# A change to a kernel

A Trainium2 kernel in Tile for eight cores. Each change is traced through the code before it is run; then its result is given, and at the end why.

## The inputs

From the reference program:

~~~python
D_MODEL = 1024
BATCH = 1
SEQ = 256
DEPTH = 1
HEAD_DIM = 64
N_HEADS_DSA = (D_MODEL // 2) // HEAD_DIM
N_HEADS_MOBA = (D_MODEL // 2) // HEAD_DIM
W_DSA = N_HEADS_DSA * HEAD_DIM
W_MOBA = N_HEADS_MOBA * HEAD_DIM
N_IDX_HEADS = 4
IDX_DIM = 64
DSA_TOPK = 256
MOBA_BLOCK = 256
MOBA_TOPK = 3
D_FF = ((8 * D_MODEL // 3 + 255) // 256) * 256
D_PLE = 256
ROPE_THETA = 10000.0
EPS = 1e-6
DSA_Q_BLOCK = 128
MOBA_Q_BLOCK = 16
IN_SPLITS = (W_DSA, HEAD_DIM, HEAD_DIM, N_IDX_HEADS * IDX_DIM, IDX_DIM, N_IDX_HEADS,
             W_MOBA, W_MOBA, W_MOBA)
N_IN = sum(IN_SPLITS)
kernel_name = "hymba_dsa_moba_hybrid_layer"
_drawn_inputs = setup_float32
def setup_float32(seed: int = 0) -> dict:
    key = jax.random.key(0)
    ks = jax.random.split(key, 16)
    f32 = jnp.float32
    nrm = lambda k, shape, fan_in: jax.random.normal(k, shape, f32) * (fan_in ** -0.5)
    gain = lambda k, n: 1.0 + 0.02 * jax.random.normal(k, (DEPTH, n), f32)
    return {
        "x": jax.random.normal(ks[0], (BATCH, SEQ, D_MODEL), f32),
        "p": jax.random.normal(ks[1], (DEPTH, BATCH, SEQ, D_PLE), f32),
        "g_attn": gain(ks[2], D_MODEL),
        "w_in": nrm(ks[3], (DEPTH, D_MODEL, N_IN), D_MODEL),
        "g_idx_k": gain(ks[4], IDX_DIM),
        "w_out": nrm(ks[5], (DEPTH, W_DSA + W_MOBA, D_MODEL), W_DSA + W_MOBA),
        "g_ffn": gain(ks[6], D_MODEL),
        "w_gate": nrm(ks[7], (DEPTH, D_MODEL, D_FF), D_MODEL),
        "w_up": nrm(ks[8], (DEPTH, D_MODEL, D_FF), D_MODEL),
        "w_down": nrm(ks[9], (DEPTH, D_FF, D_MODEL), D_FF),
        "g_ple": gain(ks[10], D_MODEL),
        "w_ple_gate": nrm(ks[11], (DEPTH, D_MODEL, D_MODEL), D_MODEL),
        "w_ple_proj": nrm(ks[12], (DEPTH, D_PLE, D_MODEL), D_PLE),
        "g_final": 1.0 + 0.02 * jax.random.normal(ks[13], (D_MODEL,), f32),
    }
def setup_float32(seed=0):
    import zlib
    import numpy as np
    out = dict(_drawn_inputs(seed))
    spreads = {}
    factors = {'g_attn': 2.886, 'g_idx_k': 4.099, 'g_ffn': 4.084, 'g_ple': 8.0, 'g_final': 2.734}
    for name, (base, spread) in spreads.items():
        noise = np.random.default_rng([zlib.crc32(name.encode()), seed]).standard_normal(out[name].shape)
        drawn = base * np.exp(spread * noise) if base else spread * noise
        out[name] = __import__('jax').numpy.asarray(drawn.astype(out[name].dtype))
    for name, factor in factors.items():
        out[name] = (out[name] * factor).astype(out[name].dtype)
    return out
def setup_inputs():
    return {k: jnp.asarray(v).astype(jnp.bfloat16) for k, v in setup_float32(0).items()}
~~~

## The kernel

This version passes the check below.

~~~python
import ml_dtypes
import numpy as np
import concourse.bass as bass
from concourse import mybir
BF = mybir.dt.bfloat16
F32 = mybir.dt.float32
ACTF = mybir.ActivationFunctionType
ALU = mybir.AluOpType
AX = mybir.AxisListType
W8 = ("core_a", "core_b", "hbm")
GROUPS = [list(range(8))]
EPS = 1e-6
NEG = -1.0e30
MARK = -3.0e38
def input_shard_spec():
    return {
        "w_gate": (None, None, W8),
        "w_up": (None, None, W8),
        "w_down": (None, W8, None),
        "p": (None, None, W8, None),
    }
def dchunk(c):
    return 2 * (c % 4) + c // 4
def _tables():
    half = 32
    inv = 10000.0 ** (-np.arange(half, dtype=np.float64) / half)
    ang = np.arange(256, dtype=np.float64)[:, None] * inv[None, :]
    cos, sin = np.cos(ang), np.sin(ang)
    cs = np.concatenate([cos, cos, -sin, sin], axis=1).astype(np.float32)
    rows = cs.reshape(2, 128, 128).transpose(1, 0, 2).copy()
    own = np.zeros((8, 4, 32, 128), np.float32)
    oc = np.zeros((8, 4, 32, 256), ml_dtypes.bfloat16)
    t = np.arange(256)
    causal = np.where(t[None, :] <= t[:, None], 0.0, NEG).astype(np.float32)
    for r in range(8):
        own[r] = cs[None, 32 * r:32 * r + 32]
        oc[r] = causal[None, 32 * r:32 * r + 32].astype(ml_dtypes.bfloat16)
    grp = (np.arange(128)[:, None] % 32 == np.arange(128)[None, :] % 32).astype(np.float32)
    e4 = (np.arange(4)[:, None] == np.arange(128)[None, :] // 32).astype(np.float32).astype(ml_dtypes.bfloat16)
    return rows.reshape(128, 256), own.reshape(1024, 128), oc.reshape(1024, 256), grp, e4
class Exchange:
    def __init__(self, tc, dsts, name):
        self.dsts = dsts
        self.block = tc.collective(replica_groups=GROUPS, shared_outs=dsts, sems=len(dsts), stream=name)
        self.cc = self.block.__enter__()
    def send(self, i, src, **pattern):
        cc = self.cc
        inc = cc.remote_dma_broadcast_einops(self.dsts[i], src, remote_sem=cc.sems[i], **pattern)
        cc.wait_inc(cc.sems[i], inc, acquire=[self.dsts[i]])
    def close(self):
        self.block.__exit__(None, None, None)
def kernel(tc, ins, outs):
    nc = tc.nc
    ET = mybir.EngineType
    with tc.manual_schedule(engines={ET.PE, ET.DVE, ET.Activation, ET.Pool, ET.SP}):
        _body(tc, ins, outs)
def _body(tc, ins, outs):
    nc = tc.nc
    V, S, P, T = nc.vector, nc.scalar, nc.gpsimd, nc.tensor
    t_rows, t_own, t_oc, t_grp, t_e4 = _tables()
    d_rows = nc.inline_tensor(t_rows, name="tab_rows")
    d_own = nc.inline_tensor(t_own, name="tab_own")
    d_oc = nc.inline_tensor(t_oc, name="tab_oc")
    d_grp = nc.inline_tensor(t_grp, name="tab_grp")
    d_e4 = nc.inline_tensor(t_e4, name="tab_e4")
    SYNC = mybir.DependencyInfo(mybir.DependencyClass.Sync, mybir.DependencyReason.DATA)
    with tc.sbuf_pool(name="sb", bufs=1) as sb, tc.psum_pool(name="ps", bufs=7) as pp, \
            tc.psum_pool(name="pw", bufs=1) as pw:
        def st(shape, dt, name):
            return sb.tile(shape, dt, name=name)
        def bank(shape, dt, name):
            return pp.tile(shape, dt, name=name, tag="bank")
        dma, adma = nc.sync.dma_start, nc.scalar.dma_start
        wr = ins["w_in"][0].rearrange("(k p) n -> p k n", p=128)
        x = st([128, 2, 1024], BF, "x")
        wk = st([128, 8, 68], BF, "wk")
        gT24 = st([24, 128], BF, "gT24")
        w1 = st([128, 8, 256], BF, "w1")
        rtab = st([128, 2, 128], F32, "rtab")
        gik = st([128, 64], BF, "gik")
        grp = st([128, 128], F32, "grp")
        xq = st([128, 256], BF, "xq")
        own = st([128, 128], F32, "own")
        ocaus = st([128, 256], BF, "ocaus")
        adma(out=gT24[0:8], in_=ins["g_attn"][0].rearrange("(k p) -> k p", p=128))
        dma(out=wk[:], in_=wr[:, :, 896:964])
        dma(out=x[:, 0], in_=ins["x"][0, 0:128, :])
        adma(out=x[:, 1], in_=ins["x"][0, 128:256, :])
        adma(out=rtab[:], in_=d_rows[:, :].rearrange("p (i c) -> p i c", i=2))
        pid = nc.sync.partition_id()
        dma(out=xq[:], in_=ins["x"][0, bass.ds(pid * 32, 32), :].rearrange("t (q n) -> q t n", q=4))
        dma(out=gik[:], in_=ins["g_idx_k"][:, :].to_broadcast((128, 64)))
        dma(out=w1[:], in_=wr[:, :, 640:896])
        dma(out=own[:], in_=d_own[bass.ds(pid * 128, 128), :])
        wq = st([128, 8, 128], BF, "wq")
        wkb = st([128, 8, 128], BF, "wkb")
        wv = st([128, 8, 128], BF, "wv")
        dma(out=wkb[:, :, 64:128], in_=wr[:, :, 512:576])
        dma(out=wkb[:, :, 0:64], in_=wr[:, :, bass.ds(pid * 64 + 1476, 64)])
        dma(out=ocaus[:], in_=d_oc[bass.ds(pid * 128, 128), :])
        dma(out=grp[:], in_=d_grp[:, :])
        dma(out=wq[:, :, 64:128], in_=wr[:, :, bass.ds(pid * 64, 64)])
        dma(out=wq[:, :, 0:64], in_=wr[:, :, bass.ds(pid * 64 + 964, 64)])
        dma(out=wv[:, :, 0:64], in_=wr[:, :, 576:640])
        dma(out=wv[:, :, 64:128], in_=wr[:, :, bass.ds(pid * 64 + 1988, 64)])
        dma(out=gT24[8:16], in_=ins["g_ffn"][0].rearrange("(k p) -> k p", p=128))
        dma(out=gT24[16:24], in_=ins["g_ple"][0].rearrange("(k p) -> k p", p=128))
        wo = st([128, 8, 1024], BF, "wo")
        wg = st([128, 8, 352], BF, "wg")
        wu = st([128, 8, 352], BF, "wu")
        wd = st([128, 3, 1024], BF, "wd")
        wpp = st([128, 2, 1024], BF, "wpp")
        wpg = st([128, 8, 1024], BF, "wpg")
        e4 = st([4, 128], BF, "e4")
        gfin = st([4, 256], BF, "gfin")
        pown = st([32, 256], BF, "pown")
        wov = ins["w_out"][0].rearrange("(a h d) n -> a d h n", a=2, d=64)
        wgv = ins["w_gate"][0].rearrange("(k p) n -> p k n", p=128)
        wuv = ins["w_up"][0].rearrange("(k p) n -> p k n", p=128)
        wpv = ins["w_ple_gate"][0].rearrange("(k p) n -> p k n", p=128)
        hist = []
        def bulk(out, in_, after=None):
            i = dma(out=out, in_=in_)
            n = 3 if len(hist) < 5 else 5
            if len(hist) >= n:
                tc.add_manual_dep(i.ins, hist[-n].ins.name, SYNC, reason="bulk load throttle")
            if after is not None:
                tc.add_manual_dep(i.ins, after.ins.name, SYNC, reason="bulk load start")
            hist.append(i)
        for hf in range(2):
            for a in (1, 0):
                bulk(wo[64 * (1 - a):64 * (1 - a) + 64, 4 * hf:4 * hf + 4], wov[a, :, 4 * hf:4 * hf + 4])
        dma(out=e4[:], in_=d_e4[:, :])
        dma(out=gfin[:], in_=ins["g_final"].rearrange("(q n) -> q n", q=4))
        dma(out=pown[:], in_=ins["p"][0, 0])
        bulk(wpp[:, 0], ins["w_ple_proj"][0, 0:128, :])
        wz = st([128, 512], BF, "wz")
        V.memset(wz[:], 0.0)
        ident = st([128, 128], BF, "ident")
        P.memset(ident[:], 0.0)
        P.affine_select(out=ident[:], in_=ident[:], pattern=[[-1, 128]], compare_op=ALU.not_equal,
                        fill=1.0, base=0, channel_multiplier=1)
        idf = st([128, 128], F32, "idf")
        P.memset(idf[:], 0.0)
        P.affine_select(out=idf[:], in_=idf[:], pattern=[[-1, 128]], compare_op=ALU.not_equal,
                        fill=1.0, base=0, channel_multiplier=1)
        idn = st([128, 128], F32, "idn")
        P.memset(idn[:], 0.0)
        P.affine_select(out=idn[:], in_=idn[:], pattern=[[-1, 128]], compare_op=ALU.not_equal,
                        fill=-1.0, base=0, channel_multiplier=1)
        mhalf = st([128, 4], F32, "mhalf")
        P.memset(mhalf[:], -0.5)
        phalf = st([128, 1], F32, "phalf")
        P.memset(phalf[:], 0.5)
        onef = st([128, 128], F32, "onef")
        P.memset(onef[:], 1.0)
        ones = st([128, 1], BF, "ones")
        P.memset(ones[:], 1.0)
        caus = st([128, 2, 256], BF, "caus")
        P.memset(caus[:], 0.0)
        for i in range(2):
            P.affine_select(out=caus[:, i], in_=caus[:, i], pattern=[[-1, 256]], compare_op=ALU.is_ge,
                            fill=NEG, base=128 * i, channel_multiplier=1)
        wps = pw.tile([128, 512], F32, name="wps")
        def warm(n, w=512):
            for _ in range(n):
                T.matmul(wps[:, 0:w], wz[:, 0:128], wz[:, 0:w], start=True, stop=True)
        warm(5)
        gps = bank([128, 8], BF, "gps")
        T.transpose(gps[:], gT24[0:8], ident[0:8, 0:8])
        warm(2)
        gT = st([128, 24], F32, "gT")
        V.tensor_copy(out=gT[:, 0:8], in_=gps[:])
        wkf = st([128, 8, 64], F32, "wkf")
        wkh = st([128, 8, 64], BF, "wkh")
        wkl = st([128, 8, 64], BF, "wkl")
        gbc = gT[:, 0:8].unsqueeze(2).to_broadcast((128, 8, 64))
        P.tensor_tensor(out=wkf[:], in0=wk[:, :, 0:64], in1=gbc, op=ALU.mult)
        V.tensor_tensor(out=wkh[:], in0=wk[:, :, 0:64], in1=gbc, op=ALU.mult)
        P.tensor_tensor(out=wkl[:], in0=wkf[:], in1=wkh[:], op=ALU.subtract)
        xR = st([128, 8, 256], BF, "xR")
        tps = {}
        for i in range(2):
            for hf in range(2):
                tp = bank([128, 4, 128], BF, "tp")
                tps[i, hf] = tp
                for k in range(4):
                    kx = 4 * hf + k
                    T.transpose(tp[:, k], x[:, i, 128 * kx:128 * kx + 128], ident[:])
        def evac_x(i, hf, eng):
            o = xR[:, 4 * hf:4 * hf + 4, 128 * i:128 * i + 128]
            if eng is V:
                V.tensor_copy(out=o, in_=tps[i, hf][:])
            else:
                S.activation(out=o, in_=tps[i, hf][:], func=ACTF.Copy)
        junk = st([128, 1024], F32, "junk")
        junk2 = st([128, 1024], F32, "junk2")
        ms = st([128, 3], F32, "ms")
        V.tensor_tensor_reduce(out=junk[:, 0:512], in0=x[:, 0, 0:512], in1=x[:, 0, 0:512], scale=1.0 / 1024.0, scalar=0.0,
                               op0=ALU.mult, op1=ALU.add, accum_out=ms[:, 2:3])
        S.activation(out=junk[:, 512:1024], in_=x[:, 0, 512:1024], func=ACTF.Square, scale=1.0 / 32.0, accum_out=ms[:, 0:1])
        S.activation(out=junk2[:], in_=x[:, 1], func=ACTF.Square, scale=1.0 / 32.0, accum_out=ms[:, 1:2])
        evac_x(0, 0, V)
        evac_x(0, 1, V)
        evac_x(1, 0, V)
        evac_x(1, 1, S)
        gtab = st([128, 2, 192], F32, "gtab")
        for i in range(2):
            P.tensor_tensor(out=gtab[:, i, 0:64], in0=rtab[:, i, 0:64], in1=gik[:], op=ALU.mult)
            P.tensor_tensor(out=gtab[:, i, 64:96], in0=rtab[:, i, 64:96], in1=gik[:, 32:64], op=ALU.mult)
            P.tensor_tensor(out=gtab[:, i, 96:128], in0=rtab[:, i, 96:128], in1=gik[:, 0:32], op=ALU.mult)
        P.tensor_tensor(out=gtab[:, :, 128:192], in0=gtab[:, :, 0:64], in1=gtab[:, :, 64:128], op=ALU.add)
        tpo = bank([128, 2, 128], BF, "tpo")
        xTf = st([128, 8, 32], F32, "xTf")
        xTo = st([128, 8, 32], BF, "xTo")
        xTl = st([128, 8, 32], BF, "xTl")
        def gain(lo):
            return gT[:, lo:lo + 8].rearrange("p (q h) -> p h q", h=2).unsqueeze(3).to_broadcast((128, 2, 4, 32))
        kip = bank([128, 2, 64], F32, "kip")
        def kip_mm(i):
            for j, w_ in enumerate((wkh, wkl)):
                for k in range(8):
                    T.matmul(kip[:, i], xR[:, k, 128 * i:128 * i + 128], w_[:, k],
                             start=(k == 0 and j == 0), stop=(k == 7 and j == 1))
        for hf in range(2):
            T.transpose(tpo[:, hf], xq[:, 128 * hf:128 * hf + 128], ident[:])
        kip_mm(0)
        kip_mm(1)
        bst = st([128, 2, 6], F32, "bst")
        mv = st([128, 2, 2], F32, "mv")
        me = st([128, 4], F32, "me")
        em = st([128, 2], F32, "em")
        rs4 = st([128, 4], F32, "rs4")
        ka_ = st([128, 2, 64], F32, "ka_")
        kb_ = st([128, 2, 64], F32, "kb_")
        kz = st([128, 2, 64], F32, "kz")
        kc = st([128, 2, 64], F32, "kc")
        V.tensor_tensor(out=xTf[:].rearrange("p (h q) t -> p h q t", h=2),
                        in0=tpo[:].rearrange("p h (q t) -> p h q t", q=4), in1=gain(0), op=ALU.mult)
        V.tensor_scalar(out=me[:, 0:1], in0=ms[:, 0:1], scalar1=ms[:, 2:3], scalar2=EPS, op0=ALU.add, op1=ALU.add)
        V.tensor_scalar(out=me[:, 1:2], in0=ms[:, 1:2], scalar1=EPS, scalar2=None, op0=ALU.add)
        V.tensor_copy(out=xTo[:], in_=xTf[:])
        V.tensor_scalar(out=em[:], in0=me[:, 0:2], scalar1=EPS, scalar2=None, op0=ALU.mult)
        V.tensor_tensor(out=xTl[:], in0=xTf[:], in1=xTo[:], op=ALU.subtract)
        for i in range(2):
            V.bn_stats(out=bst[:, i], in_=kip[:, i])
        for i in range(2):
            V.bn_aggr(out=mv[:, i], in_=bst[:, i])
        V.tensor_tensor(out=kb_[:, :, 0:32], in0=kip[:, :, 32:64], in1=gtab[:, :, 64:96], op=ALU.mult)
        V.tensor_tensor(out=me[:, 2:4], in0=mv[:, :, 1], in1=em[:], op=ALU.add)
        V.tensor_tensor(out=ka_[:], in0=kip[:], in1=gtab[:, :, 0:64], op=ALU.mult)
        V.tensor_tensor(out=kb_[:, :, 32:64], in0=kip[:, :, 0:32], in1=gtab[:, :, 96:128], op=ALU.mult)
        qip = bank([128, 64], F32, "qip")
        wip = bank([128, 1], F32, "wip")
        for ps_, wf in ((qip, lambda d, h: w1[:, d, 64 * h:64 + 64 * h]),
                        (wip, lambda d, h: wk[:, d, 64 + h:65 + h])):
            for k in range(8):
                for j, xs in enumerate((xTo, xTl)):
                    for h in range(4):
                        T.matmul(ps_[32 * h:32 * h + 32, :], xs[:, k], wf(dchunk(k), h),
                                 start=(k == 0 and j == 0), stop=(k == 7 and j == 1), tile_position=(0, 32 * h))
        xT = st([128, 8, 256], BF, "xT")
        def gained_x(k, eng):
            if eng is S:
                S.activation(out=xT[:, k], in_=xR[:, k], func=ACTF.Copy, scale=gT[:, k:k + 1])
            else:
                eng.tensor_scalar(out=xT[:, k], in0=xR[:, k], scalar1=gT[:, k:k + 1], scalar2=None, op0=ALU.mult)
        rtd = st([128, 2, 2, 128], F32, "rtd")
        S.activation(out=rtd[:].rearrange("p i s (r c) -> p (i s) r c", r=2),
                     in_=rtab[:].rearrange("p i (s c) -> p (i s) c", s=2).unsqueeze(2).to_broadcast((128, 4, 2, 64)),
                     func=ACTF.Copy)
        gained_x(0, S)
        rst, krs = rs4[:, 0:2], rs4[:, 2:4]
        for i in range(2):
            P.tensor_tensor(out=krs[:, i:i + 1], in0=me[:, 2 + i:3 + i], in1=mhalf[:, 0:1], op=ALU.pow)
        P.tensor_tensor(out=rst, in0=me[:, 0:2], in1=mhalf[:, 0:2], op=ALU.pow)
        gm = st([128, 2, 64], F32, "gm")
        for i in range(2):
            S.activation(out=gm[:, i], in_=gtab[:, i, 128:192], func=ACTF.Copy, scale=mv[:, i, 0:1])
        qa_ = st([128, 64], F32, "qa_")
        qb_ = st([128, 64], F32, "qb_")
        qio = st([128, 64], F32, "qio")
        wis = st([128, 1], F32, "wis")
        V.tensor_tensor(out=qa_[:], in0=qip[:], in1=own[:, 0:64], op=ALU.mult)
        V.tensor_tensor(out=kz[:], in0=ka_[:], in1=kb_[:], op=ALU.add)
        V.tensor_tensor(out=qb_[:, 0:32], in0=qip[:, 32:64], in1=own[:, 64:96], op=ALU.mult)
        V.tensor_tensor(out=kc[:], in0=gm[:], in1=kz[:], op=ALU.subtract)
        V.tensor_tensor(out=qb_[:, 32:64], in0=qip[:, 0:32], in1=own[:, 96:128], op=ALU.mult)
        V.tensor_tensor(out=qio[:], in0=qa_[:], in1=qb_[:], op=ALU.add)
        dg = st([128, 2, 128], F32, "dg")
        drs = st([128, 2, 128], F32, "drs")
        for i in range(2):
            S.activation(out=dg[:, i], in_=idn[:], func=ACTF.Copy, scale=krs[:, i:i + 1])
        S.activation(out=wis[:], in_=wip[:], func=ACTF.Copy)
        for k in (6, 7):
            gained_x(k, P)
        def head_mm(ps_, w_, ks=range(8)):
            for k in ks:
                T.matmul(ps_[:], w_[:, k], xT[:, k], start=(k == 0), stop=(k == 7))
        tbp = bank([128, 2, 256], F32, "tbp")
        def tab_mm(i, ss):
            for s in ss:
                T.matmul(tbp[:, s, 128 * i:128 * i + 128], rtd[:, i, s], drs[:, i], start=True, stop=True)
        ssp = bank([128, 256], F32, "ssp")
        T.matmul(ssp[:], ident[:], ocaus[:], start=True, stop=False)
        itps = [bank([64, 128], F32, f"itp{i}") for i in range(2)]
        itq = bank([64, 128], F32, "itq")
        T.matmul(itps[0][:], kc[:, 0], dg[:, 0], start=True, stop=True)
        T.transpose(itq[:], qio[:], idf[:])
        T.matmul(itps[1][:], kc[:, 1], dg[:, 1], start=True, stop=True)
        kp, qp = (bank([128, 256], F32, n) for n in ("kp", "qp"))
        head_mm(kp, wkb, range(1))
        iT = st([64, 384], F32, "iT")
        def row_diag(i):
            S.activation(out=drs[:, i], in_=idf[:], func=ACTF.Copy, scale=rst[:, i:i + 1])
        S.activation(out=iT[:, 0:128], in_=itps[0][:], func=ACTF.Copy)
        V.tensor_copy(out=iT[:, 256:384], in_=itq[:])
        row_diag(0)
        S.activation(out=iT[:, 128:256], in_=itps[1][:], func=ACTF.Copy)
        row_diag(1)
        cs = st([128, 2, 256], F32, "cs")
        relw = st([128, 256], F32, "relw")
        HS = [slice(0, 128), slice(128, 256)]
        scps = [bank([128, 128], F32, f"scp{j}") for j in range(2)]
        for j, h in enumerate(HS):
            T.matmul(scps[j][:], iT[:, 256:384], iT[:, h], start=True, stop=True)
        tab_mm(0, (0,))
        gained_x(3, V)
        gained_x(4, V)
        gained_x(1, S)
        gained_x(2, S)
        gained_x(5, S)
        for j, h in enumerate(HS):
            V.tensor_scalar(out=relw[:, h], in0=scps[j][:], scalar1=0.0, scalar2=wis[:], op0=ALU.max, op1=ALU.mult)
        for j, h in enumerate(HS):
            T.matmul(ssp[:, h], grp[:], relw[:, h], start=False, stop=(j == 1))
        tab_mm(1, (0,))
        tab_mm(0, (1,))
        tab_mm(1, (1,))
        head_mm(kp, wkb, range(1, 8))
        head_mm(qp, wq)
        S.activation(out=cs[:], in_=tbp[:], func=ACTF.Copy)
        qaR = st([128, 2, 8, 32], BF, "qaR")
        yT = st([128, 8, 32], BF, "yT")
        ybR = yT[0:64]
        ex_qa = Exchange(tc, [qaR[64:128]], "qa")
        def rope(ps_, name):
            raw = st([128, 2, 256], F32, name + "raw")
            prd = st([128, 2, 256], BF, name + "prd")
            S.activation(out=raw[:, 0], in_=ps_[:], func=ACTF.Copy)
            P.tensor_tensor(out=prd[:, 0], in0=raw[:, 0], in1=cs[:, 0], op=ALU.mult)
            for c in range(4):
                lo = 32 * (c ^ 1)
                S.activation(out=raw[32 * c:32 * c + 32, 1], in_=ps_[lo:lo + 32], func=ACTF.Copy)
            last = P.tensor_tensor(out=prd[:, 1], in0=raw[:, 1], in1=cs[:, 1], op=ALU.mult)
            return prd, last
        K, _ = rope(kp, "k")
        Q, qlast = rope(qp, "q")
        for hf in range(4):
            bulk(wg[:, 2 * hf:2 * hf + 2], wgv[:, 2 * hf:2 * hf + 2], after=qlast if hf == 0 else None)
            bulk(wu[:, 2 * hf:2 * hf + 2], wuv[:, 2 * hf:2 * hf + 2])
        def logits(ps_, q_of, lo, n, start):
            for a in range(2):
                for b in range(2):
                    T.matmul(ps_[:, 0:n], q_of(a), K[lo:lo + 64, b, 0:n], start=(start and a + b == 0), stop=(a + b == 2))
        ex_qa.send(0, Q[64:128].rearrange("p s (S t) -> p s S t", S=8), rearrange="R p s S t -> S p s R t")
        ex_qa.close()
        ex_yb = Exchange(tc, [ybR], "yb")
        gps2 = bank([128, 24], BF, "gps2")
        T.transpose(gps2[:], gT24[:], ident[0:24, 0:24])
        S.activation(out=gT[:, 8:24], in_=gps2[:, 8:24], func=ACTF.Copy)
        vp = bank([128, 2, 128], F32, "vp")
        vab = st([128, 2, 128], BF, "vab")
        for i in range(2):
            for k in range(8):
                T.matmul(vp[:, i], xT[:, k, 128 * i:128 * i + 128], wv[:, k], start=(k == 0), stop=(k == 7))
        for i in range(2):
            S.activation(out=vab[:, i], in_=vp[:, i], func=ACTF.Copy, scale=rst[:, i:i + 1])
        warm(3)
        cur = [ssp]
        def topk_round(rd, between=None):
            m8 = st([128, 8], F32, f"m8_{rd}")
            V.max(out=m8[:], in_=cur[0][:])
            if between is not None:
                between()
            nxt = st([128, 256], F32, f"work{rd}")
            V.match_replace(out=nxt[:], in_to_replace=m8[:], in_values=cur[0][:], imm_value=MARK)
            cur[0] = nxt
        class Softmax:
            def __init__(self, lp, mask, n, name):
                self.lp, self.mask, self.n, self.name = lp, mask, n, name
            def max(self):
                self.nb = st([128, 1], F32, self.name + "nb")
                self.ml = st([128, self.n], F32, self.name + "l")
                V.tensor_tensor_reduce(out=self.ml[:], in0=self.lp, in1=self.mask, scale=-0.125, scalar=3.0e38,
                                       op0=ALU.add, op1=ALU.min, accum_out=self.nb[:])
            def exp(self):
                self.pr = st([128, self.n], BF, self.name + "p")
                self.sm = st([128, 1], F32, self.name + "s")
                self.ex = S.activation(out=self.pr[:], in_=self.ml[:], func=ACTF.Exp, scale=-1.0, bias=self.nb[:],
                             accum_out=self.sm[:])
            def recip(self):
                self.ri = st([128, 1], F32, self.name + "r")
                V.reciprocal(out=self.ri[:], in_=self.sm[:])
            def norm(self):
                self.pn = st([128, self.n], BF, self.name + "pn")
                V.tensor_scalar(out=self.pn[:], in0=self.pr[:], scalar1=self.ri[:], scalar2=None, op0=ALU.mult)
        mb = []
        for i in range(2):
            n = 128 * (i + 1)
            lp = bank([128, 256], F32, "lp")
            logits(lp, lambda a: Q[0:64, a, 128 * i:128 * i + 128], 0, n, True)
            mb.append(Softmax(lp[:, 0:n], caus[:, i, 0:n], n, f"mb{i}"))
        sbias = st([128, 256], BF, "sbias")
        dls = [bank([128, 256], F32, f"dl{e}") for e in range(2)]
        for e in range(2):
            T.matmul(dls[e][:], ident[:], ocaus[:], start=True, stop=False)
        ds = []
        for e in range(2):
            logits(dls[e], lambda a: qaR[64:128, a, 4 * e:4 * e + 4], 64, 256, False)
            ds.append(Softmax(dls[e][:], sbias[:], 256, f"ds{e}"))
        def mb_logits(i):
            mb[i].max()
            mb[i].exp()
        for rd in range(8):
            topk_round(rd, {6: lambda: mb_logits(0), 7: mb[0].recip}.get(rd))
            if rd == 6:
                mb_logits(1)
        mb[1].recip()
        V.tensor_scalar(out=sbias[:], in0=cur[0][:], scalar1=-2.0e38, scalar2=NEG, op0=ALU.is_gt, op1=ALU.mult)
        mb[0].norm()
        ds[0].max()
        mb[1].norm()
        ds[1].max()
        ds[0].exp()
        ds[1].exp()
        warm(3)
        ptp = bank([128, 3, 128], BF, "ptp")
        T.transpose(ptp[:, 0], mb[0].pn[:, 0:128], ident[:])
        T.transpose(ptp[:, 1], mb[1].pn[:, 0:128], ident[:])
        T.transpose(ptp[:, 2], mb[1].pn[:, 128:256], ident[:])
        ptp2 = bank([128, 2, 32], BF, "ptp2")
        for k in range(2):
            T.transpose(ptp2[:, k], pown[:, 128 * k:128 * k + 128], ident[0:32, 0:32])
        pTo = st([128, 2, 32], BF, "pTo")
        gfp = bank([128, 256], F32, "gfp")
        T.matmul(gfp[:], e4[:], gfin[:], start=True, stop=True)
        pT = st([128, 3, 128], BF, "pT")
        V.tensor_copy(out=pT[:], in_=ptp[:])
        ybp = bank([64, 256], F32, "ybp")
        ybs = st([64, 8, 32], BF, "ybs")
        dtps = [bank([128, 2, 128], BF, f"dtp{e}") for e in range(2)]
        dTs = [st([128, 2, 128], BF, f"dT{e}") for e in range(2)]
        yaps = [bank([128, 128], F32, f"yap{e}") for e in range(2)]
        def dsa_t(e):
            for s in range(2):
                T.transpose(dtps[e][:, s], ds[e].pn[:, 128 * s:128 * s + 128], ident[:])
        def dsa_v(e):
            for s in range(2):
                T.matmul(yaps[e][64:128], vab[:, s, 0:64], dTs[e][:, s], start=(s == 0), stop=(s == 1), tile_position=(0, 64))
        ds[0].recip()
        ds[0].norm()
        ds[1].recip()
        ds[1].norm()
        T.matmul(ybp[:], vab[:, 0, 64:128], pT[:, 0:2], start=True, stop=False)
        T.matmul(ybp[:, 128:256], vab[:, 1, 64:128], pT[:, 2], start=False, stop=True)
        ybi = S.activation(out=ybs[:], in_=ybp[:], func=ACTF.Copy)
        ex_yb.send(0, ybs[:], rearrange="R p S t -> S p R t")
        ex_yb.close()
        hpss = [bank([128, 128], F32, f"hps{hf}") for hf in range(2)]
        for hf in range(2):
            T.matmul(hpss[hf][:], ident[:], xq[:, 128 * hf:128 * hf + 128], start=True, stop=False)
        dsa_t(0)
        V.tensor_copy(out=dTs[0][:], in_=dtps[0][:])
        dsa_t(1)
        V.tensor_copy(out=dTs[1][:], in_=dtps[1][:])
        dsa_v(0)
        S.activation(out=yT[64:128, 0:4], in_=yaps[0][64:128], func=ACTF.Copy)
        S.activation(out=pTo[:], in_=ptp2[:], func=ACTF.Copy)
        gfb = st([128, 256], F32, "gfb")
        S.activation(out=gfb[:], in_=gfp[:], func=ACTF.Copy)
        dsa_v(1)
        V.tensor_copy(out=yT[64:128, 4:8], in_=yaps[1][64:128])
        bulk(wpp[:, 1], ins["w_ple_proj"][0, 128:256, :], after=ybi)
        bulk(wd[:, 0], ins["w_down"][0, 0:128, :])
        bulk(wd[0:96, 2], ins["w_down"][0, 256:352, :])
        FC = [(0, 1), (1, 1), (2, 2), (4, 2), (6, 2)]
        fA = [st([128, 8, 32 * n], BF, f"fA{i}") for i, (_, n) in enumerate(FC)]
        rA = st([128, 8, 32], F32, "rA")
        ex_f = Exchange(tc, [f[:] for f in fA] + [rA[:]], "f")
        hb = st([128, 256], BF, "hb")
        ftps = [bank([128, 128], BF, f"ftp{hf}") for hf in range(2)]
        jk1 = st([128, 256], F32, "jk1")
        mq1 = st([128, 2], F32, "mq1")
        fT = st([128, 8, 32], BF, "fT")
        g1 = gT[:, 8:16].rearrange("p (q h) -> p h q", h=2)
        for hf in range(2):
            sl = slice(128 * hf, 128 * hf + 128)
            for h in range(8):
                for q in range(4):
                    T.matmul(hpss[hf][32 * q:32 * q + 32, :], yT[:, h], wo[:, h, 256 * q + 128 * hf:256 * q + 128 * hf + 128],
                             start=False, stop=(h == 7), tile_position=(0, 32 * q))
            if hf == 0:
                V.tensor_copy(out=hb[:, sl], in_=hpss[hf][:])
            else:
                S.activation(out=hb[:, sl], in_=hpss[hf][:], func=ACTF.Copy)
            S.activation(out=jk1[:, sl], in_=hb[:, sl], func=ACTF.Square, scale=1.0 / 32.0, accum_out=mq1[:, hf:hf + 1])
        for hf in range(2):
            T.transpose(ftps[hf][:], hb[:, 128 * hf:128 * hf + 128], ident[:])
            for i, (c, n) in enumerate(FC):
                if c // 4 != hf:
                    continue
                q0 = c % 4
                V.tensor_tensor(out=fT[:, c:c + n], in0=ftps[hf][:, 32 * q0:32 * (q0 + n)].rearrange("p (q t) -> p q t", q=n),
                                in1=g1[:, hf, q0:q0 + n].unsqueeze(2).to_broadcast((128, n, 32)), op=ALU.mult)
                ex_f.send(i, fT[:, c:c + n].rearrange("p c t -> p (c t)"), repeat="R p f -> S p R f")
        gp1 = bank([128, 1], F32, "gp1")
        for hf in range(2):
            T.matmul(gp1[:], grp[:], mq1[:, hf:hf + 1], start=(hf == 0), stop=(hf == 1))
        ppp = bank([128, 256], F32, "ppp")
        for k in range(2):
            for q in range(4):
                T.matmul(ppp[32 * q:32 * q + 32, :], pTo[:, k], wpp[:, k, 256 * q:256 * q + 256],
                         start=(k == 0), stop=(k == 1), tile_position=(0, 32 * q))
        pps = st([128, 256], F32, "pps")
        S.activation(out=pps[:], in_=ppp[:], func=ACTF.Copy, scale=0.5)
        me1 = st([128, 1], F32, "me1")
        mei = V.tensor_scalar(out=me1[:], in0=gp1[:], scalar1=EPS, scalar2=None, op0=ALU.add)
        r1 = st([128, 1], F32, "r1")
        P.tensor_tensor(out=r1[:], in0=me1[:], in1=mhalf[:, 0:1], op=ALU.pow)
        s1 = st([128, 1], F32, "s1")
        P.tensor_tensor(out=s1[:], in0=me1[:], in1=phalf[:], op=ALU.pow)
        rdg = st([128, 32], F32, "rdg")
        V.tensor_scalar(out=rdg[:], in0=grp[:, 0:32], scalar1=r1[:], scalar2=0.25, op0=ALU.mult, op1=ALU.mult)
        DB = [(0, 1), (2, 3), (4, 5), (6,), (7,)]
        rv = [st([128, 2, 128 * len(cs_)], BF, f"rv{i}") for i, cs_ in enumerate(DB)]
        sel = st([128, 16], BF, "sel")
        with nc.allow_low_precision("ones and zeros"):
            V.tensor_reduce(out=sel[:], in_=ident[:].rearrange("p (R t) -> p t R", R=8), axis=mybir.AxisListType.X, op=ALU.add)
        fv = [f[:].rearrange("p R (c t) -> p c R t", c=n)[:, j] for f, (_, n) in zip(fA, FC) for j in range(n)]
        rall = rA[:].rearrange("p R t -> p (R t)")
        act = st([128, 3, 2, 8, 16], BF, "act")
        def actv(p, mi, t):
            return act[p, mi].rearrange("p u S t -> p S u t")[:, t.start // 32:t.stop // 32]
        def rows(x):
            return x.rearrange("p (S u t) -> p S u t", u=2, t=16)
        ALL = slice(0, 256)
        MT = [(0, 128), (128, 128), (256, 96)]
        pgs = [None] * 3
        pus = [None] * 3
        gts = [None] * 3
        srs = [st([128, 256], F32, f"sr{mi}") for mi in range(3)]
        wx = st([128, 8, 128], BF, "wx")
        S.activation(out=wx[:, :, 0:96], in_=wg[:, :, 256:352], func=ACTF.Copy)
        S.activation(out=wx[:, :, 96:128], in_=wu[:, :, 320:352], func=ACTF.Copy)
        def ffn_mm(w_, ps_, mi, ks=range(8)):
            m0, mn = (0, 128) if w_ is wx else MT[mi]
            for k in ks:
                yield T.matmul(ps_[0:mn], w_[:, dchunk(k), m0:m0 + mn], fv[k],
                               start=(k == 0), stop=(k == 7))
        def gate_a(mi):
            mn = MT[mi][1]
            gs = st([128, 256], F32, f"gs{mi}")
            th = st([128, 256], F32, f"th{mi}")
            V.tensor_tensor(out=gs[0:mn], in0=pgs[mi][0:mn], in1=rall[0:mn], op=ALU.mult)
            S.activation(out=th[0:mn], in_=gs[0:mn], func=ACTF.Tanh, scale=0.5)
            gts[mi] = (th, gs)
        def gate_b(mi):
            mn = MT[mi][1]
            th, gs = gts[mi]
            V.scalar_tensor_tensor(out=srs[mi][0:mn], in0=th[0:mn], scalar=1.0, in1=gs[0:mn], op0=ALU.add, op1=ALU.mult)
        def gated(mi):
            mn = MT[mi][1]
            V.tensor_tensor(out=actv(slice(0, mn), mi, ALL), in0=rows(srs[mi][0:mn]), in1=rows(pus[mi][0:mn]), op=ALU.mult)
        for mi in range(2):
            pgs[mi] = bank([128, 256], F32, "pg")
            if mi == 0:
                pus[0] = bank([128, 256], F32, "pu")
                for k0, n in FC:
                    list(ffn_mm(wg, pgs[0], 0, range(k0, k0 + n)))
                    list(ffn_mm(wu, pus[0], 0, range(k0, k0 + n)))
                    if k0 == 2:
                        rbp = bank([128, 32], F32, "rbp")
                        T.matmul(rbp[:], onef[:], rdg[:], start=True, stop=True)
                        rbs = st([128, 32], F32, "rbs")
                        rbi = V.tensor_copy(out=rbs[:], in_=rbp[:])
                        rid = st([128, 2, 128], BF, "rid")
                        V.tensor_scalar(out=rid[:, 0], in0=ident[:], scalar1=s1[:], scalar2=None, op0=ALU.mult)
                        V.scalar_tensor_tensor(out=rid[:, 1], in0=ident[:], scalar=s1[:], in1=rid[:, 0], op0=ALU.mult, op1=ALU.subtract)
                        epr = st([128, 1], F32, "epr")
                        V.tensor_scalar(out=epr[:], in0=me1[:], scalar1=4.0 * EPS, scalar2=None, op0=ALU.mult)
                        ex_f.send(5, rbs[:], repeat="R p f -> S p R f")
                        ex_f.close()
                        ex_d = Exchange(tc, [r[:] for r in rv], "d")
            else:
                pgs[2] = bank([128, 256], F32, "pg")
                list(ffn_mm(wx, pgs[2], 2))
        puy = bank([128, 128], F32, "puy")
        for k in range(8):
            for h in range(2):
                T.matmul(puy[64 * h:64 * h + 64], wu[:, dchunk(k), 256:320], fv[k][:, 4 * h:4 * h + 4],
                         start=(k == 0), stop=(k == 7), tile_position=(0, 64 * h))
        pgs[1] = bank([128, 256], F32, "pg")
        list(ffn_mm(wg, pgs[1], 1))
        pus[1] = bank([128, 256], F32, "pu")
        list(ffn_mm(wu, pus[1], 1))
        def gated_y(h):
            t = slice(128 * h, 128 * h + 128)
            V.tensor_tensor(out=actv(slice(0, 64), 2, t), in0=rows(srs[2][0:64, t]), in1=rows(puy[64 * h:64 * h + 64]), op=ALU.mult)
        gate_a(0)
        gate_a(2)
        gate_b(0)
        gated(0)
        gate_b(2)
        gated_y(0)
        gate_a(1)
        V.tensor_tensor(out=actv(slice(64, 96), 2, ALL), in0=rows(srs[2][64:96]), in1=rows(pgs[2][96:128]), op=ALU.mult)
        gated_y(1)
        gate_b(1)
        gated(1)
        bulk(wd[:, 1], ins["w_down"][0, 128:256, :], after=mei)
        for kk in range(4):
            bulk(wpg[:, 2 * kk:2 * kk + 2], wpv[:, 2 * kk:2 * kk + 2], after=rbi if kk == 0 else None)
        PC = [4, 2, 2]
        P0 = [0, 4, 6]
        sd = [st([128, 2, 128 * len(cs_)], BF, f"sd{i}") for i, cs_ in enumerate(DB)]
        pds = [bank([128, 512], F32, "pd") for _ in DB]
        pdl = [pds[4], bank([128, 512], F32, "pd")]
        def down(b, mi, us=(0, 1)):
            m0, mn = MT[mi]
            hf, q0 = DB[b][0] // 4, DB[b][0] % 4
            n = len(DB[b])
            for u in us:
                T.matmul(pds[b][:, 128 * n * u:128 * n * u + 128 * n].rearrange("p (q x) -> p q x", x=128),
                         act[0:mn, mi, u].rearrange("p S t -> p (S t)"),
                         wd[0:mn, mi].rearrange("p (q h x) -> p h q x", h=2, x=128)[:, hf, q0:q0 + n],
                         start=(mi == 0 and u == 0), stop=(mi == 1 and u == 1))
        for mi in (0, 2):
            for b in range(2):
                down(b, mi)
        down(2, 0, (0,))
        for b, cs_ in enumerate(DB[:4]):
            for mi in ((1,) if b < 2 else (0, 2, 1)):
                down(b, mi, (1,) if b == 2 and mi == 0 else (0, 1))
            i_ = pds[b][:, 0:256 * len(cs_)].rearrange("p (u f) -> p u f", u=2)
            if b in (1, 3):
                V.tensor_scalar(out=sd[b][:], in0=i_, scalar1=0.5, scalar2=None, op0=ALU.mult)
            else:
                S.activation(out=sd[b][:], in_=i_, func=ACTF.Copy, scale=0.5)
            ex_d.send(b, sd[b][:], rearrange="R (S t) u f -> S (R t) u f")
        for u in range(2):
            for mi in (0, 2, 1):
                m0, mn = MT[mi]
                T.matmul(pdl[u][:, 0:128], act[0:mn, mi, u].rearrange("p S t -> p (S t)"), wd[0:mn, mi, 128 * dchunk(7):128 * dchunk(7) + 128],
                         start=(mi == 0), stop=(mi == 1))
            if u == 0:
                S.activation(out=sd[4][:, u], in_=pdl[u][:, 0:128], func=ACTF.Copy, scale=0.5)
            else:
                V.tensor_scalar(out=sd[4][:, u], in0=pdl[u][:, 0:128], scalar1=0.5, scalar2=None, op0=ALU.mult)
        ex_d.send(4, sd[4][:], rearrange="R (S t) u f -> S (R t) u f")
        ex_d.close()
        oA = st([128, 8, 256], BF, "oA")
        ex_o = Exchange(tc, [oA[32 * q:32 * q + 32] for q in range(4)], "o")
        dps = [bank([128, 32 * n], F32, f"dps{i}") for i, n in ((0, 4), (1, 2), (1, 2), (2, 2), (2, 2))]
        dpv = [dps[0:1], dps[1:3], dps[3:5]]
        for i, n in enumerate(PC):
            hf, q0 = P0[i] // 4, P0[i] % 4
            for u in range(2):
                for d in dpv[i]:
                    T.matmul(d[:], hb[:, 128 * hf:128 * hf + 128], rid[:, u, 32 * q0:32 * q0 + 32 * n], start=(u == 0), stop=False)
        sq = st([128, 8, 32], BF, "sq")
        hgT = st([128, 8, 32], BF, "hgT")
        h2T = st([128, 256], BF, "h2T")
        g2 = gT[:, 16:24].rearrange("p (q h) -> p h q", h=2)
        msp = bank([128, 1], F32, "msp")
        zps = bank([128, 256], F32, "zps")
        def z_mm(c):
            for q in range(4):
                T.matmul(zps[32 * q:32 * q + 32, :], hgT[:, c], wpg[:, dchunk(c), 256 * q:256 * q + 256],
                         start=(c == 0), stop=(c == 7), tile_position=(0, 32 * q))
        def s_mm(c):
            for q in range(4):
                T.matmul(msp[32 * q:32 * q + 32, :], sq[:, c], ones[:], start=(c == 0), stop=(c == 7),
                         tile_position=(0, 32 * q))
        def square(i):
            c0, n = P0[i], PC[i]
            S.activation(out=sq[:, c0:c0 + n], in_=dpv[i][0][:], func=ACTF.Square, scale=1.0 / 32.0)
        def gained(i):
            c0, n = P0[i], PC[i]
            hf, q0 = c0 // 4, c0 % 4
            V.tensor_tensor(out=hgT[:, c0:c0 + n], in0=dpv[i][-1][:].rearrange("p (q t) -> p q t", q=n),
                            in1=g2[:, hf, q0:q0 + n].unsqueeze(2).to_broadcast((128, n, 32)), op=ALU.mult)
        def h_mm(i):
            for d in dpv[i]:
                for c in range(P0[i], P0[i] + PC[i]):
                    (pc, j), = [(b, cs_.index(c)) for b, cs_ in enumerate(DB) if c in cs_]
                    for u in range(2):
                        o = 32 * (c - P0[i]) + 16 * u
                        T.matmul(d[:, o:o + 16], rv[pc][:, u, 128 * j:128 * j + 128], sel[:],
                                 start=False, stop=(c == P0[i] + PC[i] - 1 and u == 1))
            for f in ((gained, square) if i == 0 else (square, gained)):
                f(i)
        def h_copy(i):
            S.activation(out=h2T[:, 32 * P0[i]:32 * (P0[i] + PC[i])], in_=dpv[i][0][:], func=ACTF.Copy)
        def n_mm(hf):
            for q in range(4):
                T.matmul(nps[32 * q:32 * q + 32, 128 * hf:128 * hf + 128], h2T[:, 32 * (hf * 4 + q):32 * (hf * 4 + q) + 32], ident[:],
                         start=True, stop=True, tile_position=(0, 32 * q))
        h_mm(0)
        h_mm(1)
        z_mm(0)
        h_mm(2)
        for i in range(3):
            h_copy(i)
        for c in (1, 2):
            z_mm(c)
        for c in range(8):
            s_mm(c)
        for c in (3, 4, 5, 6, 7):
            z_mm(c)
        nps = bank([128, 256], F32, "nps")
        for hf in range(2):
            n_mm(hf)
        m2 = st([128, 1], F32, "m2")
        V.tensor_scalar(out=m2[:], in0=msp[:], scalar1=4.0, scalar2=epr[:], op0=ALU.mult, op1=ALU.add)
        r2h = st([128, 1], F32, "r2h")
        P.tensor_tensor(out=r2h[:], in0=m2[:], in1=mhalf[:, 0:1], op=ALU.pow)
        np_ = st([128, 256], F32, "np_")
        V.scalar_tensor_tensor(out=np_[:], in0=nps[:], scalar=r1[:], in1=pps[:], op0=ALU.mult, op1=ALU.add)
        tg = st([128, 256], F32, "tg")
        dl_ = st([128, 256], F32, "dl_")
        h3 = st([128, 256], F32, "h3")
        jk3 = st([128, 256], F32, "jk3")
        mq3 = st([128, 2], F32, "mq3")
        HS = [slice(0, 128), slice(128, 256)]
        for h in HS:
            S.activation(out=tg[:, h], in_=zps[:, h], func=ACTF.Tanh, scale=r2h[:])
        warm(3)
        for h in HS:
            V.tensor_tensor(out=dl_[:, h], in0=tg[:, h], in1=pps[:, h], op=ALU.mult)
        for h in HS:
            V.tensor_tensor(out=h3[:, h], in0=np_[:, h], in1=dl_[:, h], op=ALU.add)
        S.activation(out=jk3[:, HS[0]], in_=h3[:, HS[0]], func=ACTF.Square, scale=1.0 / 32.0, accum_out=mq3[:, 0:1])
        V.tensor_tensor_reduce(out=jk3[:, HS[1]], in0=h3[:, HS[1]], in1=h3[:, HS[1]], scale=1.0 / 1024.0, scalar=0.0,
                               op0=ALU.mult, op1=ALU.add, accum_out=mq3[:, 1:2])
        gp3 = bank([128, 2], F32, "gp3")
        T.matmul(gp3[:], grp[:], mq3[:], start=True, stop=True)
        me3 = st([128, 1], F32, "me3")
        gs3 = st([128, 2], F32, "gs3")
        V.tensor_scalar(out=gs3[:], in0=gp3[:], scalar1=0.5 * EPS, scalar2=None, op0=ALU.add, op1=ALU.add, accum_out=me3[:])
        r3 = st([128, 1], F32, "r3")
        P.tensor_tensor(out=r3[:], in0=me3[:], in1=mhalf[:, 0:1], op=ALU.pow)
        hg3 = st([128, 256], F32, "hg3")
        V.tensor_tensor(out=hg3[:], in0=h3[:], in1=gfb[:], op=ALU.mult)
        og = st([128, 256], BF, "og")
        S.activation(out=og[:, 192:256], in_=hg3[:, 192:256], func=ACTF.Copy, scale=r3[:])
        V.tensor_scalar(out=og[:, 0:192], in0=hg3[:, 0:192], scalar1=r3[:], scalar2=None, op0=ALU.mult)
        for i in range(4):
            ex_o.send(i, og[32 * i:32 * i + 32], repeat="R p f -> S p R f")
        ex_o.close()
        of = outs[0][0].rearrange("(R t) (q n) -> q t R n", t=32, q=4)
        for q in range(4):
            dma(out=of[q], in_=oA[32 * q:32 * q + 32])
~~~

## The check

Each version is built for the chip and then run in the instruction-level simulator with its race detector on. The run must end, and the outputs must be finite and agree with the reference within bounds. A version can fail by a data race, a semaphore race, a deadlock, NaN or inf, wrong values, a read of memory that it has not written, or a refusal by the build. The simulator fills memory that was never written with NaN and refuses most reads of bytes that still belong to an earlier tile. Tile gives a tile its slot at its first write; tiles of one tag take their slots in the order in which the code first writes them, while other ready work may be reordered; a deadlock over slots is found when the kernel is built.

## Change 1, to the kernel above

~~~diff
--- before.py
+++ after.py
@@ -680,7 +680,7 @@
                          start=(c == 0), stop=(c == 7), tile_position=(0, 32 * q))
         def s_mm(c):
             for q in range(4):
-                T.matmul(msp[32 * q:32 * q + 32, :], sq[:, c], ones[:], start=(c == 0), stop=(c == 7),
+                T.matmul(msp[32 * q:32 * q + 32, :], sq[:, c], ones[:], start=False, stop=(c == 7),
                          tile_position=(0, 32 * q))
         def square(i):
             c0, n = P0[i], PC[i]
@@ -708,13 +708,14 @@
                          start=True, stop=True, tile_position=(0, 32 * q))
         h_mm(0)
         h_mm(1)
-        z_mm(0)
         h_mm(2)
+        for c in range(6):
+            T.matmul(msp[:], sq[:, c].unsqueeze(1).to_broadcast((128, 4, 32)), ones[:], start=(c == 0), stop=False)
         for i in range(3):
             h_copy(i)
-        for c in (1, 2):
+        for c in (0, 1, 2):
             z_mm(c)
-        for c in range(8):
+        for c in (6, 7):
             s_mm(c)
         for c in (3, 4, 5, 6, 7):
             z_mm(c)
~~~

### Trace

1. The hunks, in order.
 - Hunk 1: `s_mm` changes `start=(c == 0)` to `start=False`. It touches `msp` (PSUM, tag "bank", [128, 1] F32), `sq` and `ones`.
 - Hunk 2a: `z_mm(0)` leaves its place between `h_mm(1)` and `h_mm(2)`. It touches `zps`, `hgT` and `wpg`.
 - Hunk 2b: six new matmuls for c = 0..5 go into `msp[:]`, with stationary `sq[:, c].unsqueeze(1).to_broadcast((128, 4, 32))`, moving `ones[:]`, `start=(c == 0)` and `stop=False`.
 - Hunk 2c: the first z loop becomes (0, 1, 2), after the `h_copy` calls.
 - Hunk 2d: the `s_mm` loop shrinks to (6, 7).

2. Hunk 1: does any matmul still open the group in `msp`? With c = 6 and 7, `s_mm` never sets the flag. The opener is now the new c = 0 matmul, written to all 128 partitions and column 0. The Trainium skill's PSUM page says a first_mm matmul clears the bits over the whole bank in the quadrants it writes, here all four, then overwrites and sets the bits. Trips c = 1..5 find the bits set and add. `s_mm(6)` writes partitions 0-31, 32-63, 64-95 and 96-127, column 0, with the bits set, so it adds; `s_mm(7)` does the same with stop set. The opener comes first in PE program order, and that skill states that matmuls start and complete in program order. Stale bank content is overwritten at c = 0.

3. Is a full-width opener followed by column tiles a sound mix? Each tile lands at `msp[32 * q:32 * q + 32, :]` with position (0, 32q), so output start and column tile agree. Every operand has K = 128 from partition 0, so no second row tile writes this bank. The mix adds no hazard.

4. Is the new stationary operand legal and the right shape? `sq[:, c]` is [128, 32]; unsqueezed it is [128, 1, 32], broadcast to [128, 4, 32], 128 columns with steps 0 and 1. The output has 128 partitions and one column, matching `ones` [128, 1]. A three-dimensional stationary operand already occurs in `qaR[64:128, a, 4 * e:4 * e + 4]`, passed through `logits` as lhsT. Dim 0 alone steps partitions, as the SBUF page requires; the later dims are ordinary step/count pairs. The Trainium skill does not say that a zero step is barred in a stationary read. Fast weight load names a column step between -1,023 and 1,024, which 0 falls inside, although the two-level pattern is not described there. Both inputs are BF and the output F32. A small residual doubt stays on this operand.

5. Are the values the same? Output row 32q + t receives the sum over p of `sq[p, c, t]`, for each q. The removed calls for c = 0..5 gave exactly that, four times over. Chunks 0..5 come from the new loop and 6, 7 from `s_mm`: eight chunks, each once, in the same order of addition. The mean square is unchanged.

6. Who writes `sq` before the reads? `square(0)` writes 0:4, `square(1)` 4:6, `square(2)` 6:8, all emitted inside `h_mm(0..2)` before the new loop. Tile draws the ACT-to-PE waits from those accesses. Closed.

7. Do moved z calls break anything? `hgT[:, 0]` comes from `gained(0)`, earlier still. c = 0 remains the first z matmul, so `start=(c == 0)` opens `zps`; 1, 2, then 3..7 follow and stop at 7. The Tanh reading `zps` is emitted later.

8. Do slots of tag "bank" deadlock? First writes used to run: six pd banks, five dps, `zps`, `msp`, `nps`, `gp3`. Now `msp` precedes `zps`. At the first `msp` write at most the five dps tiles are live, making six; `zps` makes seven, which equals bufs=7. The pd banks are released by the evacuations to `sd`, all emitted before `ex_d.send(4, ...)`, and none waits on `msp` or `zps`. `nps` then needs a dps slot: `dps[0]` is last read by `h_copy(0)`, which waits only on `h_mm(0)` and earlier ACT work. `gp3` needs another, freed by `square(1)`/`gained(1)`/`h_copy`. No wait points back to a later PE instruction.

9. Could another engine collide in the new banks? `msp` is read only by the V op making `m2`, `zps` only by Tanh, both after their groups end with synchronised dependencies. No semaphore or exchange moves: `h_mm(2)` still waits for `ex_d` data, and the later PE work merely follows it.

10. Weighing: no wrong flag, missing write, slot cycle or race was found. The riskiest new access is the zero-step stationary read; its [128, 4, 32] shape fits the 128 output partitions of `msp[:]`, and the group is opened by `start=(c == 0)` over all four quadrants. The forecast is a pass, with the remaining risk a refusal of that broadcast operand.

Verdict before the run: it passes the check (chance of passing: 90 in 100).

### Result

The version was refused by the build.

~~~text
AssertionError: matmul: the stationary operand (lhsT) lowers to [[256, 128], [0, 4], [1, 32]], which must be a [K, M] pattern with exactly one free dimension (got 3 dims including the partition dim); slice or rearrange lhsT so its free dims merge (the compiler back end: "RHS AP can only have one free dimension")
~~~

## Trying a fix

The build refuses the stationary operand of the new `msp` matmul. Its pattern is [256, 128] for the partitions of `sq` (8 × 32 elements a row), then [0, 4] from the broadcast and [1, 32] for the tokens. A step of 0 followed by 32 unit steps cannot merge into one step and count, so two free dimensions remain where lhsT may have one. The line `sq[:, c].unsqueeze(1).to_broadcast((128, 4, 32))` sets it off. A repair that keeps the full-width matmuls has to supply 128 mergeable columns that repeat chunk c four times. Storing the four copies when `square` writes `sq` does that and keeps the full-width matmuls; its input broadcast has the form already used for `rtd`. Each column tile in `s_mm` then reads one copy. No other printed lhsT repeats data through a zero step.

~~~diff
--- before.py
+++ after.py
@@ -669,5 +669,5 @@
                 for d in dpv[i]:
                     T.matmul(d[:], hb[:, 128 * hf:128 * hf + 128], rid[:, u, 32 * q0:32 * q0 + 32 * n], start=(u == 0), stop=False)
-        sq = st([128, 8, 32], BF, "sq")
+        sq = st([128, 8, 4, 32], BF, "sq")
         hgT = st([128, 8, 32], BF, "hgT")
         h2T = st([128, 256], BF, "h2T")
@@ -681,9 +681,11 @@
         def s_mm(c):
             for q in range(4):
-                T.matmul(msp[32 * q:32 * q + 32, :], sq[:, c], ones[:], start=False, stop=(c == 7),
+                T.matmul(msp[32 * q:32 * q + 32, :], sq[:, c, q], ones[:], start=False, stop=(c == 7),
                          tile_position=(0, 32 * q))
         def square(i):
             c0, n = P0[i], PC[i]
-            S.activation(out=sq[:, c0:c0 + n], in_=dpv[i][0][:], func=ACTF.Square, scale=1.0 / 32.0)
+            S.activation(out=sq[:, c0:c0 + n],
+                         in_=dpv[i][0][:].rearrange("p (c t) -> p c t", t=32).unsqueeze(2).to_broadcast((128, n, 4, 32)),
+                         func=ACTF.Square, scale=1.0 / 32.0)
         def gained(i):
             c0, n = P0[i], PC[i]
@@ -711,5 +713,5 @@
         h_mm(2)
         for c in range(6):
-            T.matmul(msp[:], sq[:, c].unsqueeze(1).to_broadcast((128, 4, 32)), ones[:], start=(c == 0), stop=False)
+            T.matmul(msp[:], sq[:, c].rearrange("p q t -> p (q t)"), ones[:], start=(c == 0), stop=False)
         for i in range(3):
             h_copy(i)
~~~

Each chunk of `sq` is now 4 × 32 adjacent elements, which merge to [1, 128], and each column tile reads a plain 32-column copy. The values and the order of addition stay. `sq` grows from 512 to 2048 bytes a partition, which the SBUF total, roughly 183 KiB by count, should bear. A full-width opener followed by column tiles already occurs in `hpss`. The broadcast PSUM read and a hidden slot fault are the remaining risks, both small. Chance of passing: 90 in 100.

The patched version passed the check.

The run confirms that the patched version builds and that its outputs pass, though it was not run on a chip. The patch cures the fault for the check: the full-width matmuls for chunks 0 to 5 stay, and every chunk adds once. It gives up SBUF space, and `square` writes four copies of each chunk, also for chunks 6 and 7, whose column tiles in `s_mm` could share one copy. No hunk was tested alone.

## Why change 1 failed

The rule, from the message, for a matmul without `perf_mode=DoubleRow`, as here, is that a stationary operand has one partition dimension and exactly one free dimension after merging. Two free dimensions with counts above one merge only if the outer step equals the inner step times the inner count. Before the change every read of `sq` as lhsT was the plain slice `sq[:, c]`, one run of adjacent elements, so nothing had to merge.

On a chip. The build refuses this version, so no program exists and nothing reaches a chip.

The trace in hindsight. Step 4 went wrong. It took the later dims as "ordinary step/count pairs" and let the operand stand, with "a small residual doubt". Whether a zero step is barred was not the deciding question: the count of free dimensions left after merging was.

Its precedent did not support it. `qaR[64:128, a, 4 * e:4 * e + 4]` has three dimensions as indexed, but it is a slice of [128, 2, 8, 32]: its free dims of 4 and 32 have steps 32 and 1, and 32 = 32 × 1, so they merge into one run of 128. The new operand has step 0 where 32 is needed. The patched version stores the copies side by side, and its free dims merge as those of `qaR` do.

Step 10 named a refusal of the broadcast operand as the remaining risk, but left it at a tenth. The accumulation check in steps 2 and 5 agrees with the flags and loops printed, and the patched version, which keeps those flags and that order of addition, passed.

To carry over. When a change feeds a matmul a broadcast or reshaped stationary operand, write out its [step, count] list and merge it: outside the DoubleRow modes only one free dimension may remain, and a step-0 repeat does not merge with a run of nonzero step, whether it stands outside or inside that run. A precedent shows that such an operand builds only if the new operand's strides merge to one free dimension too.
